# A change to a kernel

A Trainium2 kernel in raw Bass. Each change is traced through the code before it is run; then its result is given, and at the end why.

## The inputs

From the reference program:

~~~python
D_MODEL = 1024
BATCH = 1
SEQ = 512
DEPTH = 2
SB_HEAD_DIM = 64
SB_HEADS = D_MODEL // 128
SB_WIDTH = SB_HEADS * SB_HEAD_DIM
BLOCK_Q = 128
RET_HEADS = D_MODEL // 256
RET_QK_DIM = 128
RET_V_DIM = 2 * RET_QK_DIM
RET_QK_WIDTH = RET_HEADS * RET_QK_DIM
RET_V_WIDTH = RET_HEADS * RET_V_DIM
RET_CHUNK = 128
ROPE_BASE = 10000.0
SPLIT_SIZES = (SB_WIDTH, SB_WIDTH, SB_WIDTH,
               RET_QK_WIDTH, RET_QK_WIDTH, RET_V_WIDTH,
               RET_V_WIDTH,
               2 * D_MODEL)
IN_COLS = sum(SPLIT_SIZES)
SPLIT_POINTS = tuple(int(v) for v in np.cumsum(SPLIT_SIZES)[:-1])
D_FF = ((8 * D_MODEL // 3 + 127) // 128) * 128
CONV_WIDTH = 3
EPS = 1e-6
kernel_name = "hybrid_stickbreaking_retention_convffn"
_drawn_inputs = setup_inputs
def setup_inputs(seed: int = 0) -> dict:
    key = jax.random.key(seed)
    ks = jax.random.split(key, 16)
    f32 = jnp.float32
    def dense(k, shape, fan_in):
        return jax.random.normal(k, shape, f32) * fan_in ** -0.5
    def gain(k, shape):
        return 1.0 + 0.02 * jax.random.normal(k, shape, f32)
    return {
        "x": jax.random.normal(ks[0], (BATCH, SEQ, D_MODEL), f32),
        "attn_norm": gain(ks[1], (DEPTH, D_MODEL)),
        "w_in": dense(ks[2], (DEPTH, D_MODEL, IN_COLS), D_MODEL),
        "b_gate": 0.02 * jax.random.normal(ks[3], (DEPTH, 2 * D_MODEL), f32),
        "sb_w_out": dense(ks[4], (DEPTH, SB_WIDTH, D_MODEL), SB_WIDTH),
        "ret_norm": gain(ks[5], (DEPTH, RET_V_WIDTH)),
        "ret_w_out": dense(ks[6], (DEPTH, RET_V_WIDTH, D_MODEL), RET_V_WIDTH),
        "w_o": dense(ks[7], (DEPTH, D_MODEL, D_MODEL), D_MODEL),
        "ffn_norm": gain(ks[8], (DEPTH, D_MODEL)),
        "w_up": dense(ks[9], (DEPTH, D_MODEL, 2 * D_FF), D_MODEL),
        "conv_w": dense(ks[10], (DEPTH, CONV_WIDTH, D_FF), CONV_WIDTH),
        "conv_b": 0.02 * jax.random.normal(ks[11], (DEPTH, D_FF), f32),
        "w_down": dense(ks[12], (DEPTH, D_FF, D_MODEL), D_FF),
        "final_norm": gain(ks[13], (D_MODEL,)),
    }
def setup_inputs(seed=0):
    import zlib
    import numpy as np
    out = dict(_drawn_inputs(seed))
    spreads = {}
    factors = {'b_gate': 8.0, 'ret_norm': 5.769, 'ffn_norm': 2.809, 'conv_b': 3.518, 'final_norm': 2.749}
    for name, (base, spread) in spreads.items():
        noise = np.random.default_rng([zlib.crc32(name.encode()), seed]).standard_normal(out[name].shape)
        drawn = base * np.exp(spread * noise) if base else spread * noise
        out[name] = __import__('jax').numpy.asarray(drawn.astype(out[name].dtype))
    for name, factor in factors.items():
        out[name] = (out[name] * factor).astype(out[name].dtype)
    return out
~~~

## The kernel

This version passes the check below. Parts that the changes do not touch are left out, as marked.

~~~python
from contextlib import ExitStack
import concourse.bass as bass
from concourse import mybir
ALU = mybir.AluOpType
ACT = mybir.ActivationFunctionType
F32 = mybir.dt.float32
F32R = mybir.dt.float32r
BF16 = mybir.dt.bfloat16
P = 128
S = 512
D = 1024
DEPTH = 2
KT = D // P
TT = S // P
SB_HEADS = 8
SB_PAIRS = SB_HEADS // 2
RET_HEADS = 4
FT = 22
EPS = 1e-6
RING = 4
SLAB = 1024
AHEAD = 3
V_SLABS = 12
IN_UNITS = 20
# ... lines 25 to 29 left out
SLABS = DOWN0 + FT
SLOT_USES = [(SLABS - s + RING - 1) // RING for s in range(RING)]
WO_TILE = 2 * (IN_UNITS + 8)
UP_TILE = WO_TILE + 8
DOWN_TILE = UP_TILE + 2 * FT
TILES = DOWN_TILE + 8
TILE_CREDIT = 8
SLOT_CREDIT = RING
PAR_ATTN, PAR_FFN, PAR_RET, PAR_BG, PAR_CONV = 0, 8, 16, 24, 40
NPAR = PAR_CONV + 4 * FT
BLK = {0: 0, 1: 512, 3: 896, 2: 1024}
WIDTH = {c: S - P * c for c in range(TT)}
ECOLS = 1280
DECS = 2 * S + RET_HEADS
CHUNK_DECAY = [(1.0 - 2.0 ** (-5 - r)) ** P for r in range(RET_HEADS)]
QK_AT = {17 + 3 * h if h else 16: h for h in range(SB_HEADS)}
TURN_AT = {19 + 3 * h: h for h in range(SB_HEADS)}
PV_AT = {20 + 3 * h: h for h in range(SB_HEADS)}
RA_AT = {42 + 3 * r: r for r in range(RET_HEADS)}
RB_AT = {43 + 3 * r: r for r in range(RET_HEADS)}
RC_AT = {44 + 3 * r: r for r in range(RET_HEADS)}
RT_AT = {45 + 3 * r if r < RET_HEADS - 1 else 55: r for r in range(RET_HEADS)}
NORM1_AT = 3
GR_TILE, GATE_TILE = 16, 24
SILU_AT = 42
SIGMOID_AT = {46: range(0, 10), 51: range(10, 16)}
DVE_OUT = 6
EARLY = 2
def unit_at(i):
    if V_SLABS <= i < YA0 and (i - V_SLABS) % 2 == 1:
        j = (i - V_SLABS) // 2
        for kind, first, n in (("qk", 0, 4), ("rot", 4, 4), ("gr", 8, 4), ("gate", 12, 8)):
            if first <= j < first + n:
                return kind, j - first, j
    if YA0 <= i < YB0:
        return "ya", i - YA0, IN_UNITS + i - YA0
    if YB0 <= i < WO0 and (i - YB0) % 2 == 1:
        return "yb", (i - YB0) // 2, IN_UNITS + 4 + (i - YB0) // 2
    if WO0 <= i < UP0 and (i - WO0) % 2 == 1:
        return "wo", (i - WO0) // 2, IN_UNITS + 8 + (i - WO0) // 2
    return None
def trunk(nc, xt, wts, par, consts, rope, decay, out):
    with ExitStack() as ctx:
        def sem(name):
            return ctx.enter_context(nc.semaphore(name))
        at = [(nc.sbuf_base + 31) // 32 * 32]
        def sb(name, shape, dt, where=None):
            n = 1
            for s in shape[1:]:
                n *= s
            size = n * {BF16: 2, mybir.dt.uint8: 1}.get(dt, 4)
            if where is None:
                where = at[0]
                at[0] += (size + 31) // 32 * 32
            return nc.alloc_sbuf_tensor_at(name, shape, dt, offset=where)
        K = 1024
        x = sb("x", [P, KT, S], F32)
        u_hi = sb("u_hi", [P, KT, S], F32R)
        u_lo = sb("u_lo", [P, KT, S], F32R)
        w_hi = sb("w_hi", [P, RING, SLAB], F32R)
        ring_at = at[0]
        w_raw = sb("w_raw", [P, RING, SLAB], F32)
        w_lo = sb("w_lo", [P, RING, SLAB], F32R, ring_at)
        rinv = sb("rinv", [P, S], F32)
        pars = sb("pars", [P, DEPTH * NPAR + KT], F32)
# ... lines 95 to 100 left out
        rcol = sb("rcol", [P, TT], F32)
# ... lines 102 to 105 left out
        M = at[0]
        QK, VS, RQK, VR_, SG_, G_ = M, M + 16 * K, M + 32 * K, M + 48 * K, M + 64 * K, M + 80 * K
        TMP = M + 112 * K
# ... lines 109 to 129 left out
        gate = sb("gate", [P, 2 * KT, S], F32, G_)
        m_lo = sb("m_lo", [P, KT, S], F32R, G_)
        m_hi = sb("m_hi", [P, KT, S], F32R, G_ + 16 * K)
        att = sb("att", [P, ECOLS], F32, TMP)
        beta = sb("beta", [P, ECOLS], F32, G_ + 16 * K)
        sp_hi = sb("sp_hi", [P, ECOLS], F32R, G_ + 16 * K)
        sp_lo = sb("sp_lo", [P, ECOLS], F32R, TMP)
        ynorm = sb("ynorm", [P, TT, 256], F32, TMP + 5 * K)
        g_hi = sb("g_hi", [P, FT, S], F32R, M)
        g_lo = sb("g_lo", [P, FT, S], F32R, M + 44 * K)
        ca = sb("ca", [P, 2, S + 8], F32, M + 88 * K)
        cb_at = M + 88 * K + 8 * (S + 8)
        cb = sb("cb", [P, 2, S], F32, cb_at)
        cc = sb("cc", [P, 2, S], F32, cb_at + 4 * K)
        sq = sb("sq", [P, S], F32, TMP)
        ssum = sb("ssum", [P, S], F32, TMP + 2 * K)
        assert TMP + 9 * K <= nc.sbuf_usable_end, (TMP + 9 * K, nc.sbuf_usable_end)
        ps = ctx.enter_context(nc.psum_tensor("ps", [P, 8, 512], F32))
        psf = ps[:, :, :].rearrange("p b n -> p (b n)")
        E0 = 4 * 512
        s_x = [sem(f"s_x{k}") for k in range(KT)]
        s_par = sem("s_par")
        s_cst = sem("s_cst")
        s_dec = sem("s_dec")
        s_cc = sem("s_cc")
        s_land = [sem(f"s_land{s}") for s in range(RING)]
        s_hi = sem("s_hi")
        s_lo = sem("s_lo")
        s_free = sem("s_free")
        s_part = sem("s_part")
        s_tile = sem("s_tile")
        s_vt = sem("s_vt")
        s_sq = sem("s_sq")
        s_nrm = sem("s_nrm")
        s_rt = sem("s_rt")
        s_r = sem("s_r")
        s_uh = sem("s_uh")
        s_ul = sem("s_ul")
# ... lines 168 to 218 left out
        s_fin = sem("s_fin")
        s_finp = sem("s_finp")
        s_out = sem("s_out")
        s_outp = sem("s_outp")
        def pcol(l, c):
            return pars[:, bass.ds(l * NPAR + c, 1)]
        block = ctx.enter_context(nc.Block())
        @block.sync
        def _(sp):
            def load(l, slot, i):
                sp.dma_start(w_raw[:, slot, :], wts[bass.ds(l * SLABS + i, 1), :, :]
                             .rearrange("a p n -> (a p) n")).then_inc(s_land[slot], 16)
            for k in range(EARLY):
                sp.dma_start(x[:, k, :], xt[:, k, :]).then_inc(s_x[k], 16)
            for l in range(DEPTH):
                for i, need in enumerate((3, 4, 1, 2)):
                    if i == 1:
                        sp.wait_ge(s_x[EARLY - 1], 16)
                    sp.wait_ge(s_free, l * SLABS + need)
                    load(l, i, i)
                with sp.Fori(1, SLABS // RING) as r:
                    for j in range(RING):
                        sp.wait_ge(s_free, l * SLABS + r * RING + j + 1)
                        load(l, j, r * RING + j)
                for i in range(SLABS // RING * RING, SLABS):
                    sp.wait_ge(s_free, l * SLABS + i + 1)
                    load(l, i % RING, i)
            for k in range(DVE_OUT):
                sp.wait_ge(s_fin, k + 1)
                sp.dma_start(out[k], gate[:, k, :]).then_inc(s_out, 16)
            sp.wait_ge(s_out, 16 * DVE_OUT)
        @block.gpsimd
        def _(pool):
            def sum_squares(count, tile_of, tiles=KT):
                for k in range(tiles):
                    pool.wait_ge(s_x[k], 16)
                    pool.wait_ge(s_tile, tile_of(k))
                    dst = ssum if k == 0 else sq
                    if k > 0:
                        pool.wait_ge(s_sq, count + 2 * k - 1)
                    nc.gpsimd.tensor_tensor(dst[:], x[:, k, :], x[:, k, :], ALU.mult).then_inc(s_sq, 1)
                    if k > 0:
                        pool.wait_ge(s_sq, count + 2 * k)
                        nc.gpsimd.tensor_tensor(ssum[:], ssum[:], sq[:], ALU.add).then_inc(s_sq, 1)
            pool.dma_start(cst[:], consts[:, 0:3, :]).then_inc(s_cst, 16)
            pool.dma_start(gate[:, 0, 0:2 * P].rearrange("p (a b) -> p a b", a=2), consts[:, 3:5, :]).then_inc(s_cst, 16)
            pool.wait_ge(s_par, 16)
            for k in range(EARLY + 1, KT):
                pool.dma_start(x[:, k, :], xt[:, k, :]).then_inc(s_x[k], 16)
            pool.wait_ge(s_cst, 32)
            nc.gpsimd.tensor_copy(live[:], gate[:, 0, P:2 * P]).then_inc(s_cc, 1)
            nc.gpsimd.memset(mark[:], 0).then_inc(s_cc, 1)
            pool.wait_ge(s_cc, 2)
            for c in range(TT):
                nc.gpsimd.tensor_copy(mark[:, BLK[c] + WIDTH[c] - P:BLK[c] + WIDTH[c]], gate[:, 0, 0:P]).then_inc(s_cc, 1)
            for l in range(DEPTH):
                sum_squares(l * 30, lambda k: l * TILES + k + 1)
                for h in range(SB_HEADS):
                    pool.wait_ge(s_beta, l * 8 + h + 1)
                    for c in range(TT):
                        o = BLK[c] + WIDTH[c]
                        nc.gpsimd.tensor_tensor(beta[:, o - P:o], beta[:, o - P:o], live[:], ALU.mult).then_inc(s_live, 1)
                for r in range(RET_HEADS):
                    n = 4 * 2 * r + 8
                    pool.wait_ge(s_bn, l * 32 + n)
                    nc.gpsimd.tensor_tensor(rstd[:, 0, :], mv[:, :, 1], epsw, ALU.add).then_inc(s_rs, 1)
                    pool.wait_ge(s_rs, l * 8 + 2 * r + 1)
                    nc.gpsimd.tensor_tensor(rstd[:, 1, :], rstd[:, 0, :], halff, ALU.pow).then_inc(s_rs, 1)
                sum_squares(l * 30 + 15, lambda k: l * TILES + TILE_CREDIT + WO_TILE + k + 1)
            sum_squares(DEPTH * 30, lambda k: DEPTH * TILES + k + 1, 4)
            for k in (4, 5):
                pool.wait_ge(s_fsq, k - 3)
                pool.wait_ge(s_sq, DEPTH * 30 + 3 + k)
                nc.gpsimd.tensor_tensor(ssum[:], ssum[:], gate[:, KT + k, :], ALU.add).then_inc(s_sq, 1)
            pool.wait_ge(s_gx, KT - DVE_OUT)
            pool.wait_ge(s_r, DEPTH * 3 + 1)
            for k in range(DVE_OUT, KT):
                nc.gpsimd.tensor_tensor(gate[:, k, :], gate[:, k, :], rinv[:], ALU.mult).then_inc(s_finp, 1)
            for k in range(DVE_OUT, KT):
                pool.wait_ge(s_finp, k - DVE_OUT + 1)
                pool.dma_start(out[k], gate[:, k, :]).then_inc(s_outp, 16)
            pool.wait_ge(s_outp, 16 * (KT - DVE_OUT))
        @block.scalar
        def _(act):
            def split_hi(l, i, g=0):
                s = i % RING
                act.wait_ge(s_land[s], l * (16 * SLOT_USES[s]) + g * 16 + 16 * (i // RING + 1))
                nc.scalar.activation(w_hi[:, s, :], w_raw[:, s, :], ACT.Copy).then_inc(s_hi, 1)
            def slab_done(l, i, g=0):
                act.wait_ge(s_free, l * SLABS + g * 4 + (i + 1 + SLOT_CREDIT))
            def root(l, n):
                act.wait_ge(s_cst, 32)
                act.wait_ge(s_nrm, l * 3 + n + 1)
                if n == 0:
                    nc.scalar.activation(rcol[:], ps[:, 2, 0:TT], ACT.Sqrt, bias=epsf, scale=1.0 / D).then_inc(s_rt, 1)
                else:
                    nc.scalar.activation(rinv[:], ps[:, 3 if n == 1 else 4, :], ACT.Sqrt, bias=epsf,
                                         scale=1.0 / D).then_inc(s_rt, 1)
            act.dma_start(pars[:], par).then_inc(s_par, 16)
            act.wait_ge(s_par, 16)
            def u_high(k, gain):
                nc.scalar.activation(u_hi[:, k, :], x[:, k, :], ACT.Copy, scale=gain).then_inc(s_uh, 1)
            def o_high(l, h):
                b, p = 64 * (h % 2), h // 2
                act.wait_ge(s_os, l * 8 + h + 1)
                nc.scalar.activation(osb[b:b + 64, p, 0, :], otmp[b:b + 64, :], ACT.Copy).then_inc(s_oh, 1)
            for k in range(EARLY):
                act.wait_ge(s_x[k], 16)
                u_high(k, pars[:, PAR_ATTN + k:PAR_ATTN + k + 1])
            act.dma_start(x[:, EARLY, :], xt[:, EARLY, :]).then_inc(s_x[EARLY], 16)
            for l in range(DEPTH):
                split_hi(l, 0)
                for k in range(EARLY, KT):
                    act.wait_ge(s_x[k], 16)
                    act.wait_ge(s_tile, l * TILES + k + 1)
                    u_high(k, pcol(l, PAR_ATTN + k))
                    if k - EARLY + 1 < AHEAD:
                        split_hi(l, k - EARLY + 1)
                act.dma_start(cs[:], rope).then_inc(s_cs, 16)
                for i in range(UP0):
                    if i == NORM1_AT:
                        root(l, 0)
                        root(l, 1)
                    if i in (3, 7, 11):
                        g = i // 4
                        slab_done(l, i)
                        if g == 0:
                            act.wait_ge(s_r, l * 3 + 1)
                        for tt in range(TT):
                            bank = (0 if g == 1 else 4) + tt
# ... lines 349 to 351 left out
                            else:
                                dst = v_r[:, 2 * g - 2:2 * g, tt, :]
                                src = ps[:, bank, :].rearrange("p (h e) -> p h e", h=2)
                            nc.scalar.activation(dst, src, ACT.Copy, scale=rcol[:, tt:tt + 1]).then_inc(s_vt, 1)
                    if i in TURN_AT:
                        h = TURN_AT[i]
                        act.wait_ge(s_turn, l * 8 + h + 1)
                        nc.scalar.activation(sp_hi[:], psf[:, E0:E0 + ECOLS], ACT.Copy).then_inc(s_ah, 1)
                    if i in PV_AT:
                        h = PV_AT[i]
                        b, p = 64 * (h % 2), h // 2
                        act.wait_ge(s_pv, l * 8 + h + 1)
                        nc.scalar.activation(otmp[b:b + 64, :], ps[64 - b:128 - b, 7, :], ACT.Copy).then_inc(s_ot, 1)
                        if h == SB_HEADS - 1:
                            act.dma_start(dec[:], decay).then_inc(s_dec, 16)
# ... lines 367 to 373 left out
                    if i in RB_AT:
                        r = RB_AT[i]
                        act.wait_ge(s_kv, l * 4 + r + 1)
                        nc.scalar.activation(state[:, 0, :], ps[:, 5, 0:256], ACT.Copy).then_inc(s_st1, 1)
                    if i in RT_AT:
                        r = RT_AT[i]
                        for e in range(2):
                            act.wait_ge(s_of, l * 8 + 2 * r + e + 1 + 1)
                            nc.scalar.activation(or_hi[:, 2 * r + e, :], sg[:, 2 * r + e, :], ACT.Copy).then_inc(s_orh, 1)
                    u = unit_at(i)
                    if u:
                        kind, j, n = u
                        for t in range(2):
                            if kind == "qk":
                                hi, p = (q2, k2)[j % 2], 2 * (j // 2) + t
                                act.wait_ge(s_tile, l * TILES + TILE_CREDIT + 2 * n + t + 1)
                                for b in (0, 64):
                                    nc.scalar.activation(hi[b:b + 64, 2 * p + b // 64, :], qk_tmp[b:b + 64, t, :], ACT.Copy).then_inc(s_qh, 1)
                            if kind == "yb":
                                act.wait_ge(s_m, l * 8 + 2 * j + t + 1)
                                nc.scalar.activation(m_hi[:, 2 * j + t, :], gate[:, 2 * j + t, :], ACT.Copy).then_inc(s_mh, 1)
                            if kind == "wo":
                                act.wait_ge(s_tile, l * TILES + TILE_CREDIT + 2 * n + t + 1)
                                u_high(2 * j + t, pcol(l, PAR_FFN + 2 * j + t))
                        if kind == "qk" and j % 2 == 0:
                            act.wait_ge(s_qh, l * 16 + 4 * j + 4)
                            for b in (0, 64):
                                heads = q2[:, 2 * j:2 * j + 4, :].rearrange("p (t e) s -> p t e s", e=2)[:, :, b // 64, :]
                                act.dma_start(heads[64 - b:128 - b].bitcast(F32), heads[b:b + 64].bitcast(F32)).then_inc(s_qd[j // 2], 16)
# ... lines 403 to 410 left out
                    if i == SILU_AT:
                        for k in range(KT):
                            act.wait_ge(s_tile, l * TILES + TILE_CREDIT + GR_TILE + k + 1)
                            nc.scalar.activation(sg[:, k, :], sg[:, k, :], ACT.Silu).then_inc(s_gr, 1)
                    if i in SIGMOID_AT:
                        for k in SIGMOID_AT[i]:
                            act.wait_ge(s_tile, l * TILES + TILE_CREDIT + GATE_TILE + k + 1)
                            nc.scalar.activation(gate[:, k, :], gate[:, k, :], ACT.Sigmoid,
                                                 bias=pcol(l, PAR_BG + k)).then_inc(s_gate, 1)
                root(l, 2)
                with act.Fori(0, FT // 2) as g:
                    for j in range(4):
                        split_hi(l, UP0 + j + AHEAD, g)
                        if j % 2 == 1:
# ... lines 425 to 433 left out
                            act.wait_ge(s_gf, l * FT + g * 2 + (h + 1))
                            nc.scalar.activation(g_hi[:, bass.ds(f, 1), :], cb[:, h:h + 1, :], ACT.Copy).then_inc(s_gh, 1)
                for i in range(DOWN0, SLABS):
                    if i + AHEAD < SLABS:
                        split_hi(l, i + AHEAD)
                    if i == DOWN0 + 10 and l + 1 < DEPTH:
                        for k in range(EARLY):
                            act.wait_ge(s_tile, l * TILES + TILE_CREDIT + DOWN_TILE + k + 1)
                            u_high(k, pcol(l + 1, PAR_ATTN + k))
            for k in range(4, KT):
                act.wait_ge(s_tile, DEPTH * TILES + k + 1)
                nc.scalar.activation(gate[:, KT + k, :], x[:, k, :], ACT.Square).then_inc(s_fsq, 1)
            act.wait_ge(s_nrm, DEPTH * 3 + 1)
            nc.scalar.activation(rinv[:], ps[:, 4, :], ACT.Sqrt, bias=epsf, scale=1.0 / D).then_inc(s_rt, 1)
        @block.vector
        def _(dve):
            def split_lo(l, i, g=0):
                s = i % RING
                dve.wait_ge(s_hi, l * SLABS + g * 4 + (i + 1))
                nc.vector.tensor_tensor(w_lo[:, s, :], w_raw[:, s, :], w_hi[:, s, :].bitcast(F32), ALU.subtract).then_inc(s_lo, 1)
            def slab_done(l, i, g=0):
                dve.wait_ge(s_free, l * SLABS + g * 4 + (i + 1 + SLOT_CREDIT))
            def u_low(count, k, gain):
                dve.wait_ge(s_uh, count + k + 1)
                nc.vector.scalar_tensor_tensor(out=u_lo[:, k, :], in0=x[:, k, :], scalar=gain, in1=u_hi[:, k, :].bitcast(F32),
                                               op0=ALU.mult, op1=ALU.subtract).then_inc(s_ul, 1)
            def o_low(l, h):
                b, p = 64 * (h % 2), h // 2
                dve.wait_ge(s_oh, l * 8 + h + 1)
                nc.vector.tensor_tensor(osb[b:b + 64, p, 1, :], otmp[b:b + 64, :], osb[b:b + 64, p, 0, :].bitcast(F32),
                                        ALU.subtract).then_inc(s_ol, 1)
            def last_tile(l):
                dve.wait_ge(s_free, l * SLABS + SLOT_CREDIT)
                nc.vector.tensor_tensor(x[:, KT - 1, :], x[:, KT - 1, :], ps[:, 3, :], ALU.add).then_inc(s_tile, 1)
            nc.vector.sem_inc(s_tile, TILE_CREDIT)
            nc.vector.sem_inc(s_ol, 1)
            nc.vector.sem_inc(s_of, 1)
            nc.vector.sem_inc(s_gl, 1)
            dve.wait_ge(s_par, 16)
            for k in range(EARLY):
                dve.wait_ge(s_x[k], 16)
                u_low(0, k, pars[:, PAR_ATTN + k:PAR_ATTN + k + 1])
            for l in range(DEPTH):
                split_lo(l, 0)
                for k in range(EARLY, KT):
                    dve.wait_ge(s_x[k], 16)
                    if k == KT - 1 and l > 0:
                        last_tile(l)
                    u_low(l * 16, k, pcol(l, PAR_ATTN + k))
                    if k - EARLY + 1 < AHEAD:
                        split_lo(l, k - EARLY + 1)
                for i in range(UP0):
                    if i == NORM1_AT:
                        dve.wait_ge(s_rt, l * 3 + 1)
                        nc.vector.reciprocal(rcol[:], rcol[:]).then_inc(s_r, 1)
                        dve.wait_ge(s_rt, l * 3 + 2)
                        nc.vector.reciprocal(rinv[:], rinv[:]).then_inc(s_r, 1)
                        dve.wait_ge(s_r, l * 3 + 2)
                        dve.wait_ge(s_cs, l * 16 + 16)
                        for a in range(2):
                            nc.vector.tensor_tensor(cs[:, a, :], cs[:, a, :], rinv[:], ALU.mult).then_inc(s_csr, 1)
                    if i == 3:
                        for tt in range(TT):
                            dve.wait_ge(s_vt, l * 12 + tt + 1)
                            src = ps[:, 4 + tt, :].rearrange("p (h e) -> p h e", h=SB_HEADS)
                            nc.vector.scalar_tensor_tensor(out=v2[:, tt, :, 1, :], in0=src, scalar=rcol[:, tt:tt + 1],
                                                           in1=v2[:, tt, :, 0, :].bitcast(F32), op0=ALU.mult,
                                                           op1=ALU.subtract).then_inc(s_vl, 1)
                    if i in TURN_AT:
                        dve.wait_ge(s_ah, l * 8 + TURN_AT[i] + 1)
                        nc.vector.tensor_tensor(sp_lo[:], psf[:, E0:E0 + ECOLS], sp_hi[:].bitcast(F32), ALU.subtract).then_inc(s_al, 1)
                    if i in PV_AT:
                        h = PV_AT[i]
                        b, p = 64 * (h % 2), h // 2
                        dve.wait_ge(s_ot, l * 8 + h + 1)
                        nc.vector.tensor_tensor(otmp[b:b + 64, :], ps[b:b + 64, 7, :], otmp[b:b + 64, :], ALU.add).then_inc(s_os, 1)
                        if h == SB_HEADS - 1:
                            o_low(l, h)
                    if i in RT_AT:
# ... lines 513 to 515 left out
                        for e in range(2):
                            k = 2 * r + e
                            nc.vector.scalar_tensor_tensor(out=sg[:, k, :], in0=ps[:, 6 + e, :], scalar=pcol(l, PAR_RET + k),
                                                           in1=sg[:, k, :], op0=ALU.mult, op1=ALU.mult).then_inc(s_of, 1)
                        for e in range(2):
                            k = 2 * r + e
# ... lines 522 to 687 left out
        def _(pe):
            def slab_ready(l, i, g=0):
                pe.wait_ge(s_lo, l * SLABS + g * 4 + (i + 1))
            def three(dst, a_hi, a_lo, b_hi, b_lo, start, stop):
                nc.tensor.matmul(dst, a_hi, b_hi, start=start, stop=False)
                nc.tensor.matmul(dst, a_hi, b_lo, start=False, stop=False)
                return nc.tensor.matmul(dst, a_lo, b_hi, start=False, stop=stop)
            def unit_tail(slot, r_hi, r_lo, k0, pair):
                for t in range(2):
                    for kk in range(4):
                        c = kk * 256 + t * P
                        mm = three(ps[:, 2 * pair + t, :], w_hi[:, slot, c:c + P], w_lo[:, slot, c:c + P],
                                   r_hi[:, k0 + kk, :], r_lo[:, k0 + kk, :], False, kk == 3)
                    mm.then_inc(s_part if t == 0 else s_free, 1)
            def unit_slab(slot, r_hi, r_lo, k0, first, last, pair, before_k=None, before_tile=None):
                for kk in range(4):
                    if before_k:
                        before_k(k0 + kk)
                    for t in range(2):
                        if kk == 0 and first:
                            before_tile(t)
                        c = kk * 256 + t * P
                        mm = three(ps[:, 2 * pair + t, :], w_hi[:, slot, c:c + P], w_lo[:, slot, c:c + P],
                                   r_hi[:, k0 + kk, :], r_lo[:, k0 + kk, :], first and kk == 0, last and kk == 3)
                mm.then_inc(s_free, 1)
            def v_slab(slot, k0, first, last, quad, before_k, before_tile):
                for kk in range(2):
                    before_k(k0 + kk)
                    for tt in range(TT):
                        if kk == 0 and first:
                            before_tile(tt)
                        c = kk * 512
                        mm = three(ps[:, 4 * quad + tt, :], u_hi[:, k0 + kk, tt * P:(tt + 1) * P], u_lo[:, k0 + kk, tt * P:(tt + 1) * P],
                                   w_hi[:, slot, c:c + 512], w_lo[:, slot, c:c + 512], first and kk == 0, last and kk == 1)
                mm.then_inc(s_free, 1)
            def scores(l, h):
                b, p = 64 * (h % 2), h // 2
                pe.wait_ge(s_ql, l * 16 + (6, 8, 14, 16)[p])
                pe.wait_ge(s_qd[p // 2], l * 32 + 32)
                if h == 0:
                    pe.wait_ge(s_vt, l * 12 + 12)
                for c in (0, 1, 3, 2):
                    t = TT - 1 - c
                    nc.tensor.matmul(psf[:, E0 + BLK[c]:E0 + BLK[c] + WIDTH[c]], q2[:, h, t * P:(t + 1) * P],
                                     k2[:, h, 0:WIDTH[c]], start=(c != 3), stop=False, skip_group_check=True)
                for c in (0, 1, 3, 2):
                    t = TT - 1 - c
                    mm = nc.tensor.matmul(psf[:, E0 + BLK[c]:E0 + BLK[c] + WIDTH[c]], q_lo[b:b + 64, p, t * P:(t + 1) * P],
                                          k2[b:b + 64, h, 0:WIDTH[c]], start=False, stop=(c != 1), skip_group_check=True)
                mm.then_inc(s_qk, 1)
            def turn(l, h):
                pe.wait_ge(s_a, l * 8 + h + 1)
                for c in (0, 1, 3, 2):
                    for t in range(c, TT):
                        o = E0 + BLK[c] + (t - c) * P
                        a = BLK[TT - 1 - t] + c * P
                        mm = nc.tensor.transpose(psf[:, o:o + P], beta[:, a:a + P], idf)
                mm.then_inc(s_turn, 1)
            def weigh(l, h):
                pe.wait_ge(s_al, l * 8 + h + 1)
                if h > 0:
                    pe.wait_ge(s_os, l * 8 + h)
                pe.wait_ge(s_vt, l * 12 + 12)
                for c in range(TT):
                    for n, a_part in enumerate((sp_hi, sp_lo)):
                        mm = nc.tensor.matmul(ps[:, 7, c * P:S], v2[:, c, h, :, :],
                                              a_part[:, BLK[c]:BLK[c] + WIDTH[c]], start=(c == 0 and n == 0),
                                              stop=(c == TT - 1 and n == 1), skip_group_check=True)
                mm.then_inc(s_pv, 1)
            def ret_scores(l, r):
                for c in range(TT - 1):
                    mm = nc.tensor.transpose(ps[:, 5, c * P:(c + 1) * P], qk_r[:, r, 1, c * P:(c + 1) * P], idf)
                mm.then_inc(s_kt, 1)
                for c in range(TT):
                    mm = nc.tensor.matmul(ps[:, 4, c * P:(c + 1) * P], qk_r[:, r, 1, c * P:(c + 1) * P],
                                          qk_r[:, r, 0, c * P:(c + 1) * P], start=True, stop=True)
                mm.then_inc(s_s, 1)
            def ret_inner(l, r):
                pe.wait_ge(s_sd, l * 4 + r + 1)
                pe.wait_ge(s_ktc, l * 4 + r + 1)
                for c in range(TT - 1):
                    mm = nc.tensor.matmul(ps[:, 5, c * 256:c * 256 + 256] if c < 2 else ps[:, 4, 0:256], k_t[:, c, :],
                                          v_r[:, r, c, :], start=True, stop=True)
                mm.then_inc(s_kv, 1)
                for j in range(TT):
                    nc.tensor.matmul(ps[:, 6 + j // 2, (j % 2) * 256:(j % 2) * 256 + 256], att[:, j * P:(j + 1) * P],
                                     v_r[:, r, j, :], start=(j % 2 == 0), stop=(j == 0), skip_group_check=True)
            def ret_cross(l, r):
                pe.wait_ge(s_qx, l * 4 + r + 1)
                pe.wait_ge(s_st, l * 8 + 2 * r + 2)
                for j in range(1, TT):
                    mm = nc.tensor.matmul(ps[:, 6 + j // 2, (j % 2) * 256:(j % 2) * 256 + 256], q_x[:, j - 1, :],
                                          state[:, j - 1, :], start=False, stop=True, skip_group_check=True)
                mm.then_inc(s_o, 1)
            nc.tensor.sem_inc(s_free, SLOT_CREDIT)
            for l in range(DEPTH):
                for i in range(UP0):
                    slab_ready(l, i)
                    slot = i % RING
                    if i < V_SLABS:
                        g, q = i // 4, i % 4
                        def operand(k):
                            if g == 0:
                                pe.wait_ge(s_ul, l * 16 + k + 1)
                        def bank_free(tt):
                            if g == 0:
                                pe.wait_ge(s_tile, l * TILES + tt + 1)
                            elif g == 1:
                                pe.wait_ge(s_tile, l * TILES + 4 + tt + 1)
                                if tt == 2:
                                    pe.wait_ge(s_rt, l * 3 + 1)
                                if tt == 3:
                                    pe.wait_ge(s_rt, l * 3 + 2)
                            else:
                                pe.wait_ge(s_vl, l * 4 + tt + 1)
                        v_slab(slot, 2 * q, q == 0, q == 3, 0 if g == 1 else 1, operand, bank_free)
                    elif i < YA0:
                        j, half = (i - V_SLABS) // 2, (i - V_SLABS) % 2
                        def bank_free(t):
                            if j < 2:
                                pe.wait_ge(s_vt, l * 12 + 4 + 2 * j + t + 1)
                            else:
                                pe.wait_ge(s_tile, l * TILES + TILE_CREDIT + 2 * (j - 2) + t + 1)
                        unit_slab(slot, u_hi, u_lo, 4 * half, half == 0, half == 1, j % 2, None, bank_free)
                    else:
# ... lines 813 to 819 left out
                        def bank_free(t):
                            pe.wait_ge(s_tile, l * TILES + TILE_CREDIT + 2 * (n - 2) + t + 1)
                        def operand(k):
                            if i < YB0:
                                pe.wait_ge(s_ol, l * 8 + 8 + 1)
                            elif i < WO0:
                                pe.wait_ge(s_orl, l * 8 + k + 1)
                            else:
                                pe.wait_ge(s_ml, l * 8 + k + 1)
# ... lines 829 to 871 left out
                        def bank_free(t):
                            pe.wait_ge(s_tile, l * TILES + g * 4 + (TILE_CREDIT + UP_TILE + 2 * (h - 2) + t + 1))
                        def operand(k):
                            if first:
                                pe.wait_ge(s_ul, l * 16 + 8 + k + 1)
# ... lines 877 to 912 left out
def kernel(x, attn_norm, w_in, b_gate, sb_w_out, ret_norm, ret_w_out, w_o,
# ... lines 914 to 918 left out
    def unit_slabs(w):
        k, n = w.shape
        return w.reshape(k // 512, 4, P, n // 256, 256).transpose(3, 0, 2, 1, 4).reshape(-1, P, SLAB)
    def group_slabs(w):
        k, n = w.shape
        return w.reshape(k // 256, 2, P, n // 512, 512).transpose(3, 0, 2, 1, 4).reshape(-1, P, SLAB)
    def cols(v):
        return np.asarray(v).reshape(-1, P).T
    slabs, pars = [], []
# ... lines 928 to 970 left out
    aps = [nc.dram_tensor(n, a.shape, mybir.dt.from_np(a.dtype), kind="ExternalInput").ap() for n, a in arrays.items()]
    out = nc.dram_tensor("out", (KT, P, S), F32, kind="ExternalOutput").ap()
# ... lines 973 to 977 left out
~~~

## The check

Each version is built for the chip and then run in the instruction-level simulator with its race detector on. The run must end, and the outputs must be finite and agree with the reference within bounds. A version can fail by a data race, a semaphore race, a deadlock, NaN or inf, wrong values, a read of memory that it has not written, or a refusal by the build. The simulator fills memory that was never written with NaN and refuses most reads of bytes that still belong to an earlier tile.

## Change 1, to the kernel above

~~~diff
--- before.py
+++ after.py
@@ -55,6 +55,8 @@
 SIGMOID_AT = {46: range(0, 10), 51: range(10, 16)}
 DVE_OUT = 6
 EARLY = 2
+HALF = SLAB // 2
+WARM_UP = 8
 def unit_at(i):
     if V_SLABS <= i < YA0 and (i - V_SLABS) % 2 == 1:
         j = (i - V_SLABS) // 2
@@ -141,6 +143,8 @@
         cb_at = M + 88 * K + 8 * (S + 8)
         cb = sb("cb", [P, 2, S], F32, cb_at)
         cc = sb("cc", [P, 2, S], F32, cb_at + 4 * K)
+        warm_f = sb("warm_f", [P, 256], F32, TMP + 5 * K)
+        warm = sb("warm", [P, 512], BF16, TMP + 5 * K)
         sq = sb("sq", [P, S], F32, TMP)
         ssum = sb("ssum", [P, S], F32, TMP + 2 * K)
         assert TMP + 9 * K <= nc.sbuf_usable_end, (TMP + 9 * K, nc.sbuf_usable_end)
@@ -152,6 +156,12 @@
         s_cst = sem("s_cst")
         s_dec = sem("s_dec")
         s_cc = sem("s_cc")
+        s_warm = sem("s_warm")
+        s_head = sem("s_head")
+        s_head_hi = sem("s_head_hi")
+        s_head_lo = sem("s_head_lo")
+        s_u0 = sem("s_u0")
+        s_first = sem("s_first")
         s_land = [sem(f"s_land{s}") for s in range(RING)]
         s_hi = sem("s_hi")
         s_lo = sem("s_lo")
@@ -228,14 +238,21 @@
             def load(l, slot, i):
                 sp.dma_start(w_raw[:, slot, :], wts[bass.ds(l * SLABS + i, 1), :, :]
                              .rearrange("a p n -> (a p) n")).then_inc(s_land[slot], 16)
-            for k in range(EARLY):
+            def load_x(k):
                 sp.dma_start(x[:, k, :], xt[:, k, :]).then_inc(s_x[k], 16)
+            load_x(0)
+            sp.dma_start(w_raw[:, 0, 0:HALF], wts[0, :, 0:HALF]).then_inc(s_head, 16)
+            load_x(1)
+            sp.dma_start(w_raw[:, 0, HALF:SLAB], wts[0, :, HALF:SLAB]).then_inc(s_land[0], 16)
+            for i in range(1, RING):
+                load(0, i, i)
+                load_x(2 * i)
+                load_x(2 * i + 1)
             for l in range(DEPTH):
                 for i, need in enumerate((3, 4, 1, 2)):
-                    if i == 1:
-                        sp.wait_ge(s_x[EARLY - 1], 16)
-                    sp.wait_ge(s_free, l * SLABS + need)
-                    load(l, i, i)
+                    if l > 0:
+                        sp.wait_ge(s_free, l * SLABS + need)
+                        load(l, i, i)
                 with sp.Fori(1, SLABS // RING) as r:
                     for j in range(RING):
                         sp.wait_ge(s_free, l * SLABS + r * RING + j + 1)
@@ -260,11 +277,15 @@
                     if k > 0:
                         pool.wait_ge(s_sq, count + 2 * k)
                         nc.gpsimd.tensor_tensor(ssum[:], ssum[:], sq[:], ALU.add).then_inc(s_sq, 1)
+            pool.wait_ge(s_x[3], 16)
             pool.dma_start(cst[:], consts[:, 0:3, :]).then_inc(s_cst, 16)
             pool.dma_start(gate[:, 0, 0:2 * P].rearrange("p (a b) -> p a b", a=2), consts[:, 3:5, :]).then_inc(s_cst, 16)
-            pool.wait_ge(s_par, 16)
-            for k in range(EARLY + 1, KT):
-                pool.dma_start(x[:, k, :], xt[:, k, :]).then_inc(s_x[k], 16)
+            for k in range(1, KT):
+                pool.wait_ge(s_first, k + 1)
+                if k > 1:
+                    pool.wait_ge(s_sq, k - 1)
+                nc.gpsimd.tensor_tensor(ssum[:], gate[:, KT, :] if k == 1 else ssum[:], gate[:, KT + k, :],
+                                        ALU.add).then_inc(s_sq, 1 if k < KT - 1 else 9)
             pool.wait_ge(s_cst, 32)
             nc.gpsimd.tensor_copy(live[:], gate[:, 0, P:2 * P]).then_inc(s_cc, 1)
             nc.gpsimd.memset(mark[:], 0).then_inc(s_cc, 1)
@@ -272,7 +293,8 @@
             for c in range(TT):
                 nc.gpsimd.tensor_copy(mark[:, BLK[c] + WIDTH[c] - P:BLK[c] + WIDTH[c]], gate[:, 0, 0:P]).then_inc(s_cc, 1)
             for l in range(DEPTH):
-                sum_squares(l * 30, lambda k: l * TILES + k + 1)
+                if l > 0:
+                    sum_squares(l * 30, lambda k: l * TILES + k + 1)
                 for h in range(SB_HEADS):
                     pool.wait_ge(s_beta, l * 8 + h + 1)
                     for c in range(TT):
@@ -315,25 +337,43 @@
                     nc.scalar.activation(rinv[:], ps[:, 3 if n == 1 else 4, :], ACT.Sqrt, bias=epsf,
                                          scale=1.0 / D).then_inc(s_rt, 1)
             act.dma_start(pars[:], par).then_inc(s_par, 16)
-            act.wait_ge(s_par, 16)
+            act.wait_ge(s_warm, 1)
+            nc.scalar.activation(rcol[:, 0:1], warm_f[:, 0:1], ACT.Sqrt)
             def u_high(k, gain):
                 nc.scalar.activation(u_hi[:, k, :], x[:, k, :], ACT.Copy, scale=gain).then_inc(s_uh, 1)
             def o_high(l, h):
                 b, p = 64 * (h % 2), h // 2
                 act.wait_ge(s_os, l * 8 + h + 1)
                 nc.scalar.activation(osb[b:b + 64, p, 0, :], otmp[b:b + 64, :], ACT.Copy).then_inc(s_oh, 1)
-            for k in range(EARLY):
-                act.wait_ge(s_x[k], 16)
-                u_high(k, pars[:, PAR_ATTN + k:PAR_ATTN + k + 1])
-            act.dma_start(x[:, EARLY, :], xt[:, EARLY, :]).then_inc(s_x[EARLY], 16)
+            def square(k):
+                nc.scalar.activation(gate[:, KT + k, :], x[:, k, :], ACT.Square).then_inc(s_first, 1)
+            act.wait_ge(s_head, 16)
+            nc.scalar.activation(w_hi[:, 0, 0:HALF], w_raw[:, 0, 0:HALF], ACT.Copy).then_inc(s_head_hi, 1)
+            act.wait_ge(s_par, 16)
+            act.wait_ge(s_x[1], 16)
+            u_high(1, pars[:, PAR_ATTN + 1:PAR_ATTN + 2])
+            act.wait_ge(s_land[0], 16)
+            nc.scalar.activation(w_hi[:, 0, HALF:SLAB], w_raw[:, 0, HALF:SLAB], ACT.Copy).then_inc(s_hi, 1)
+            act.wait_ge(s_x[0], 16)
             for l in range(DEPTH):
-                split_hi(l, 0)
-                for k in range(EARLY, KT):
-                    act.wait_ge(s_x[k], 16)
-                    act.wait_ge(s_tile, l * TILES + k + 1)
-                    u_high(k, pcol(l, PAR_ATTN + k))
-                    if k - EARLY + 1 < AHEAD:
-                        split_hi(l, k - EARLY + 1)
+                if l == 0:
+                    for i in range(1, RING):
+                        if i < AHEAD:
+                            split_hi(l, i)
+                        for k in (2 * i, 2 * i + 1):
+                            act.wait_ge(s_x[k], 16)
+                            u_high(k, pcol(l, PAR_ATTN + k))
+                        for k in (2 * i - 2, 2 * i - 1):
+                            square(k)
+                    for k in (KT - 2, KT - 1):
+                        square(k)
+                else:
+                    split_hi(l, 0)
+                    for k in range(EARLY, KT):
+                        act.wait_ge(s_tile, l * TILES + k + 1)
+                        u_high(k, pcol(l, PAR_ATTN + k))
+                        if k - EARLY + 1 < AHEAD:
+                            split_hi(l, k - EARLY + 1)
                 act.dma_start(cs[:], rope).then_inc(s_cs, 16)
                 for i in range(UP0):
                     if i == NORM1_AT:
@@ -465,23 +505,42 @@
             def last_tile(l):
                 dve.wait_ge(s_free, l * SLABS + SLOT_CREDIT)
                 nc.vector.tensor_tensor(x[:, KT - 1, :], x[:, KT - 1, :], ps[:, 3, :], ALU.add).then_inc(s_tile, 1)
+            nc.vector.memset(warm_f[:], 0.0).then_inc(s_warm, 1)
             nc.vector.sem_inc(s_tile, TILE_CREDIT)
             nc.vector.sem_inc(s_ol, 1)
             nc.vector.sem_inc(s_of, 1)
             nc.vector.sem_inc(s_gl, 1)
+            nc.vector.sem_inc(s_uh, 1)
             dve.wait_ge(s_par, 16)
-            for k in range(EARLY):
-                dve.wait_ge(s_x[k], 16)
-                u_low(0, k, pars[:, PAR_ATTN + k:PAR_ATTN + k + 1])
+            dve.wait_ge(s_x[0], 16)
+            gain0 = pars[:, PAR_ATTN:PAR_ATTN + 1]
+            nc.vector.tensor_scalar(u_hi[:, 0, :], x[:, 0, :], gain0, None, ALU.mult).then_inc(s_u0, 1)
+            dve.wait_ge(s_u0, 1)
+            u_low(0, 0, gain0)
+            dve.wait_ge(s_head_hi, 1)
+            nc.vector.tensor_tensor(w_lo[:, 0, 0:HALF], w_raw[:, 0, 0:HALF], w_hi[:, 0, 0:HALF].bitcast(F32),
+                                    ALU.subtract).then_inc(s_head_lo, 1)
+            dve.wait_ge(s_x[1], 16)
+            u_low(0, 1, pars[:, PAR_ATTN + 1:PAR_ATTN + 2])
+            dve.wait_ge(s_hi, 1)
+            nc.vector.tensor_tensor(w_lo[:, 0, HALF:SLAB], w_raw[:, 0, HALF:SLAB], w_hi[:, 0, HALF:SLAB].bitcast(F32),
+                                    ALU.subtract).then_inc(s_lo, 1)
             for l in range(DEPTH):
-                split_lo(l, 0)
-                for k in range(EARLY, KT):
-                    dve.wait_ge(s_x[k], 16)
-                    if k == KT - 1 and l > 0:
-                        last_tile(l)
-                    u_low(l * 16, k, pcol(l, PAR_ATTN + k))
-                    if k - EARLY + 1 < AHEAD:
-                        split_lo(l, k - EARLY + 1)
+                if l == 0:
+                    for i in range(1, RING):
+                        if i < AHEAD:
+                            split_lo(l, i)
+                        for k in (2 * i, 2 * i + 1):
+                            dve.wait_ge(s_x[k], 16)
+                            u_low(l * 16, k, pcol(l, PAR_ATTN + k))
+                else:
+                    split_lo(l, 0)
+                    for k in range(EARLY, KT):
+                        if k == KT - 1:
+                            last_tile(l)
+                        u_low(l * 16, k, pcol(l, PAR_ATTN + k))
+                        if k - EARLY + 1 < AHEAD:
+                            split_lo(l, k - EARLY + 1)
                 for i in range(UP0):
                     if i == NORM1_AT:
                         dve.wait_ge(s_rt, l * 3 + 1)
@@ -720,6 +779,21 @@
                         mm = three(ps[:, 4 * quad + tt, :], u_hi[:, k0 + kk, tt * P:(tt + 1) * P], u_lo[:, k0 + kk, tt * P:(tt + 1) * P],
                                    w_hi[:, slot, c:c + 512], w_lo[:, slot, c:c + 512], first and kk == 0, last and kk == 1)
                 mm.then_inc(s_free, 1)
+            def head_slab():
+                for part, need in (("hi", s_head_hi), ("u", s_ul), ("w", s_head_lo)):
+                    pe.wait_ge(need, 1)
+                    if part == "hi":
+                        pe.wait_ge(s_u0, 1)
+                    a, b = (u_lo if part == "u" else u_hi), (w_lo if part == "w" else w_hi)
+                    for tt in range(TT):
+                        nc.tensor.matmul(ps[:, 4 + tt, :], a[:, 0, tt * P:(tt + 1) * P], b[:, 0, 0:HALF],
+                                         start=(part == "hi"), stop=False)
+                slab_ready(0, 0)
+                pe.wait_ge(s_ul, 2)
+                for tt in range(TT):
+                    mm = three(ps[:, 4 + tt, :], u_hi[:, 1, tt * P:(tt + 1) * P], u_lo[:, 1, tt * P:(tt + 1) * P],
+                               w_hi[:, 0, HALF:SLAB], w_lo[:, 0, HALF:SLAB], False, False)
+                mm.then_inc(s_free, 1)
             def scores(l, h):
                 b, p = 64 * (h % 2), h // 2
                 pe.wait_ge(s_ql, l * 16 + (6, 8, 14, 16)[p])
@@ -780,8 +854,14 @@
                                           state[:, j - 1, :], start=False, stop=True, skip_group_check=True)
                 mm.then_inc(s_o, 1)
             nc.tensor.sem_inc(s_free, SLOT_CREDIT)
+            pe.wait_ge(s_warm, 1)
+            for _ in range(WARM_UP):
+                nc.tensor.matmul(ps[:, 7, :], warm[:, 0:P], warm[:], start=True, stop=True)
+            head_slab()
             for l in range(DEPTH):
                 for i in range(UP0):
+                    if l == 0 and i == 0:
+                        continue
                     slab_ready(l, i)
                     slot = i % RING
                     if i < V_SLABS:
~~~

### Trace

1. The hunks, in order.
 - `HALF`=512 and `WARM_UP`=8 are added.
 - `warm_f` and `warm` (1024 B a partition each) share bytes at TMP+5K.
 - Six semaphores are added.
 - SP loads slab 0 in two halves (`s_head`, then `s_land[0]`), all of x and slabs 1 to 3, without waits.
 - Pool waits `s_x[3]`, loads constants, then adds squares held in `gate[:, KT+k]` into `ssum`. Layer 0's `sum_squares` goes.
 - ACT gets a warm Sqrt into `rcol[:, 0:1]`, split halves of slab 0, u_high 1 to 7, and eight squares.
 - DVE gets the memset, a credit on `s_uh`, `u_hi[:, 0]` by `tensor_scalar`, and split halves.
 - PE gets eight warm matmuls into bank 7 and `head_slab` in place of slab 0.

2. Memory of `warm`. TMP+5K to TMP+6K lies inside `ynorm` (TMP+5K to 9K), clear of `att` (ends at TMP+5K), `sq` and `ssum` (end at TMP+4K). The assert already covers TMP+9K. `warm` holds 512 × 2 = 1024 B and `warm_f` 256 × 4 = 1024 B, so the zero memset writes every byte read. PE waits `s_warm`, and so does ACT. PE reads these bytes before its first `s_free` from slab 0, so later retention work follows them. Lines 109 to 129, with other aliases, are left out.

3. Slab 0 loads. Head half goes to `s_head`, second half to `s_land[0]` once, 16. The next use of slot 0 is slab 4, where `split_hi` wants 16*(4//4+1)=32: the second increment. SP's `Fori` at r=1, j=0 wants `s_free` 5, which is the credit 4 plus slab 0, supplied by `head_slab`'s last `mm.then_inc(s_free, 1)`. The dropped `s_free` waits wanted at most 4, which the credit alone met. Layer 1 keeps its `s_free` waits. x indices: 0, 1, then 2i and 2i+1 for i=1..3, all eight.

4. Can the in-place split of a half race? DVE writes `w_lo[:, 0, 0:HALF]` over `w_raw`'s first half after `s_head_hi`, so ACT's read is finished. The DMA and ACT meanwhile use bytes of the second half. DVE's second half waits `s_hi` 1, which only ACT's second copy gives. `s_hi` and `s_lo` then count slabs 1 and 2 (i < AHEAD), total 3, as in the old loop at k=2 and 3.

5. `s_uh` counts. DVE gives 1, ACT gives 1 for k=1..7: 8, as `l * 16` demands with the FFN's 8. DVE's `sem_inc` and ACT's `u_high(1)` are unordered: is the wait at 1 ambiguous? `u_low(0, 0)` comes after DVE's own increment in its program, so the wait is already met, and the data are guarded by `dve.wait_ge(s_u0, 1)`. For k=1 the wait is 2: DVE's one plus ACT's first, nothing else could supply it. For k=7 it is 8, all of them. No wait passes early. A checker that objects to two engines incrementing one semaphore would object here; that residue stays.

6. `head_slab`. Part "hi" waits `s_head_hi` and `s_u0`; "u" waits `s_ul` 1; "w" waits `s_head_lo`. The products are u_hi·w_hi, u_lo·w_hi, u_hi·w_lo, the three of `three`. `start` is true once per bank 4 to 7. The k=1 half waits `slab_ready(0, 0)` and `s_ul` 2, whose chain passes through `s_uh` 2, so `u_hi[:, 1]` is written. Slab 1 is q=1, so `first` is False; q=3 stops. The skipped `bank_free` wanted `s_tile` up to 4, given by TILE_CREDIT 8. Bank 7's warm result is zero and is overwritten by the `start` matmul; the Trainium skill says matmuls start and complete in program order.

7. Operand legality. `tensor_scalar` reads SBUF x and a [P,1] fp32 scalar and writes F32R, like `scalar_tensor_tensor` beside it. `u_lo` is x*gain minus whatever rounded value went into `u_hi`, so the engine change does not harm the split. The warm matmul is bf16 with 128 by 512 operands, one bank.

8. Squares. ACT runs squares 0,1 at i=1 (after x[0] and x[1] waits), 2,3 at i=2, 4,5 at i=3, then 6,7; each x was waited for before. They sit in gate rows 8 to 15, G_+16K to 32K, apart from Pool's constants in row 0. Pool at k=1 waits `s_first` 2 and adds rows 8 and 9; at k=4 waits 5 and `s_sq` 3; at k=7 waits 8 and `s_sq` 6. Increments: 6 ones plus 9 give 15, equal to 1+2*7. The FFN call starts at count 15 and waits 16 after its first product: consistent.

9. Is `then_inc(s_sq, 1 if k < KT - 1 else 9)` legal? The Trainium skill's key constraints say compute semaphores increment by 1. Printed precedents above 1 are DMA increments and the separate `sem_inc`. Nothing printed shows the builder refusing an amount of 9 on an engine instruction, nor accepting it. It remains open.

10. Moved order on Pool. The copies out of `gate[:, 0]` into `live` and `mark` used to precede layer 0's `s_sq` increments; now they follow them. Does anything still hold off an overwrite of gate row 0? The gate units start at slab 12+2*12+1=37, while heads start at 16, and each head's `s_live` follows these Pool copies; head 0's PV is at slab 20. The lines waiting `s_live` and `s_cc` are left out, but the printed `s_cc` counting to 6 and `s_live` protocol give an order. A left-out alias at G_ written earlier cannot be excluded.

11. Squares against `beta` at G_+16K. Pool's last square read precedes `s_sq` 15. The PE line that waits on `s_sq` is left out; the chain `s_nrm`, `s_rt`, `rinv`, `cs` then precedes beta.

12. Warm Sqrt writes `rcol[:, 0:1]` with no increment. The next write is `root(l, 0)` on ACT. The Trainium skill calls ACT's queue strict FIFO, which is an issue order. Between them ACT's own later counted instructions lead, through PE and Pool, back to `s_nrm`, and DVE reads `rcol` only after `s_rt`. Sqrt of 0 is finite.

13. Deadlock. SP waits on nothing initially. Pool's `s_x[3]` comes from SP; ACT needs only DMA, `s_warm` and later `s_nrm`; Pool needs ACT's squares, which precede ACT's `root`. `s_cst` 32 is issued by Pool before it waits on squares. No cycle. Removed Pool `s_par` is covered through `s_first`, since ACT waits `s_par` first.

14. Weighing. No printed line gives a certain failure. The remaining doubts, in the order met, are the increment of 9 at the build, the shared `s_uh`, and Pool's later reads of gate row 0. The riskiest new access is PE's read of `u_hi[:, 0]`, closed by `pe.wait_ge(s_u0, 1)`. The version is expected to pass.

Verdict before the run: it passes the check (chance of passing: 70 in 100).

### Result

The version read memory that it had not written, or went out of bounds.

~~~text
RuntimeError: Attempt to read data for sbuf tensor warm_97 (id: 54) accessed memory that's potentially conflicting with
  - warm_f_96 (line 86, 
~~~

## Trying a fix

The cut message says that a read of the sbuf tensor warm_97 touches memory potentially conflicting with warm_f_96; line 86 belongs to the entry for warm_f_96. `warm_f` and `warm` both start at TMP+5K and span 1024 bytes. The only write is `nc.vector.memset(warm_f[:], 0.0)`, after which the warm-up matmuls read `warm[:, 0:P]` and `warm[:]`. The bytes still belong to `warm_f`; step 2 counted bytes but not the owner. The added `warm_f` line and its memset set this off. A repair must write and read through one tensor. Keeping `warm` leaves the matmul operands alone; the Sqrt can read its BF16 zero. The other printed aliases are written before being read. Step 5's residue can be removed too: ACT's first `s_uh` increment is ordered neither after DVE's credit nor after the wait for 1. The credit therefore goes before the memset that gives `s_warm`.

~~~diff
--- before.py
+++ after.py
@@ -144,5 +144,4 @@
         cb = sb("cb", [P, 2, S], F32, cb_at)
         cc = sb("cc", [P, 2, S], F32, cb_at + 4 * K)
-        warm_f = sb("warm_f", [P, 256], F32, TMP + 5 * K)
         warm = sb("warm", [P, 512], BF16, TMP + 5 * K)
         sq = sb("sq", [P, S], F32, TMP)
@@ -339,5 +338,5 @@
             act.dma_start(pars[:], par).then_inc(s_par, 16)
             act.wait_ge(s_warm, 1)
-            nc.scalar.activation(rcol[:, 0:1], warm_f[:, 0:1], ACT.Sqrt)
+            nc.scalar.activation(rcol[:, 0:1], warm[:, 0:1], ACT.Sqrt)
             def u_high(k, gain):
                 nc.scalar.activation(u_hi[:, k, :], x[:, k, :], ACT.Copy, scale=gain).then_inc(s_uh, 1)
@@ -506,10 +505,10 @@
                 dve.wait_ge(s_free, l * SLABS + SLOT_CREDIT)
                 nc.vector.tensor_tensor(x[:, KT - 1, :], x[:, KT - 1, :], ps[:, 3, :], ALU.add).then_inc(s_tile, 1)
-            nc.vector.memset(warm_f[:], 0.0).then_inc(s_warm, 1)
+            nc.vector.sem_inc(s_uh, 1)
+            nc.vector.memset(warm[:], 0.0).then_inc(s_warm, 1)
             nc.vector.sem_inc(s_tile, TILE_CREDIT)
             nc.vector.sem_inc(s_ol, 1)
             nc.vector.sem_inc(s_of, 1)
             nc.vector.sem_inc(s_gl, 1)
-            nc.vector.sem_inc(s_uh, 1)
             dve.wait_ge(s_par, 16)
             dve.wait_ge(s_x[0], 16)
~~~

The memset now writes all 512 BF16 columns of `warm`, the same tensor that PE and ACT read after `s_warm`, so no other owner remains. ACT's increments of `s_uh` now follow DVE's credit through `s_warm`, and the total stays 8. No space is added. The risks left are the increment of 9 on `s_sq`, an alias in the left-out lines, and the uncounted warm Sqrt into `rcol`. A pass is more likely than not. Chance of passing: 77 in 100.

The patched version failed with a data race.

~~~text
RaceCondition: Single-core race (core 0)
WRITE(k2_66) without proper synchronization with prior op READ(gate_83) which is Pool instruction #15, but this WRITE is only synchronized with Pool instructions through #14.
Prior Instruction I-254 :  PL TensorCopy wait:S[s_cst]>=32 out=[dt.bfloat16@live_59_set:[[128, 128], [1, 128]]] in=[dt.float32@gate_83_set+128:[[8192, 128], [1, 128]]]  update:S[s_cc]++1
Current Instruction I-644 : ACT Activation wait:S[s_tile]>=11 out=[dt.float32r@k2_66_set:[[4096, 64], [1, 512]]] in=[dt.float32@qk_tmp_68_set:[[1024, 64], [1, 512]], 0, 1, 0] func=ActivationFunctionType.Copy  update:S[s_qh]++1
~~~

### A second try, on top of the first

The run no longer reports `warm`; that fault is gone, and another now shows. ACT's I-644 writes `k2_66` after `s_tile` 11. Its bytes evidently overlap `gate_83`, whose columns from 128 Pool's I-254 copies into `live` as Pool instruction #15. ACT is synchronized with Pool only through #14, likely the last addition, k=7, which raises `s_sq` to 15. Step 10 left this open, looking to `s_live` and the later gate units, but the qk unit writes `k2` before the heads. The change set this off by placing the additions ahead of `pool.wait_ge(s_cst, 32)`, where `sum_squares` used to follow the copies. The `mark` copies read the same row and have the same fault. A repair must put all five reads before the last `s_sq` increment. Moving the additions after them restores that order with no new semaphore.

~~~diff
--- before.py
+++ after.py
@@ -280,4 +280,10 @@
             pool.dma_start(cst[:], consts[:, 0:3, :]).then_inc(s_cst, 16)
             pool.dma_start(gate[:, 0, 0:2 * P].rearrange("p (a b) -> p a b", a=2), consts[:, 3:5, :]).then_inc(s_cst, 16)
+            pool.wait_ge(s_cst, 32)
+            nc.gpsimd.tensor_copy(live[:], gate[:, 0, P:2 * P]).then_inc(s_cc, 1)
+            nc.gpsimd.memset(mark[:], 0).then_inc(s_cc, 1)
+            pool.wait_ge(s_cc, 2)
+            for c in range(TT):
+                nc.gpsimd.tensor_copy(mark[:, BLK[c] + WIDTH[c] - P:BLK[c] + WIDTH[c]], gate[:, 0, 0:P]).then_inc(s_cc, 1)
             for k in range(1, KT):
                 pool.wait_ge(s_first, k + 1)
@@ -286,10 +292,4 @@
                 nc.gpsimd.tensor_tensor(ssum[:], gate[:, KT, :] if k == 1 else ssum[:], gate[:, KT + k, :],
                                         ALU.add).then_inc(s_sq, 1 if k < KT - 1 else 9)
-            pool.wait_ge(s_cst, 32)
-            nc.gpsimd.tensor_copy(live[:], gate[:, 0, P:2 * P]).then_inc(s_cc, 1)
-            nc.gpsimd.memset(mark[:], 0).then_inc(s_cc, 1)
-            pool.wait_ge(s_cc, 2)
-            for c in range(TT):
-                nc.gpsimd.tensor_copy(mark[:, BLK[c] + WIDTH[c] - P:BLK[c] + WIDTH[c]], gate[:, 0, 0:P]).then_inc(s_cc, 1)
             for l in range(DEPTH):
                 if l > 0:
~~~

All five reads of gate row 0 now precede the additions, so whatever waits for `s_sq` 15 also follows them, as in the version before the change. The counts of `s_cc` and `s_sq` are unchanged. The copies wait only on `s_cst` and `s_cc`, which need nothing from the squares, so no cycle appears. What remains is a further fault behind this one, such as an alias of gate rows 8 to 15 or wrong values; a pass is likely. Chance of passing: 84 in 100.

The patched version passed the check.

The pass confirms that one tensor name and the restored Pool order, together with the moved `s_uh` credit, suffice; the patched version was not run on a chip. The single name only satisfies the simulator's record of owners, since the same zero bytes are written and read as before; the restored order on Pool removes a real race. It gives up the additions' start ahead of the constants. "A repair must put all five reads before the last `s_sq` increment" is too strong: ACT could wait for `s_cc` 6 before the `k2` copies. No run tested the moved `s_uh` credit alone.

## Why change 1 failed

The rule that decides the first fault is in the stated check: most reads of bytes that still belong to an earlier tile are refused. Before the change neither warm tensor existed.

The second fault has an ordinary rule: a write needs a chain of waits or explicit drains that includes every earlier read of its bytes by another engine. A semaphore raised by a Pool compute instruction speaks for the compute that Pool did before that increment, not for what comes after it. Before the change the `s_sq` increments came after the reads of gate row 0, so the chain that starts at the last of them covered those reads.

A chip would not be harmed by the first read. 256 fp32 zeros and 512 bf16 zeros are the same 1024 zero bytes; the Trainium skill's VectorE page treats zero memsets of differing dtype over the same bytes as equal. `pe.wait_ge(s_warm, 1)` orders the memset before the read. Neither version was run on a chip.

The trace in hindsight. Step 2 stopped short. Its "so the zero memset writes every byte read" is true of the bytes, but it assumed that byte coverage and a semaphore suffice. The check also asks under which tensor the bytes were written. A search for a write through `warm` would have shown none before the PE read.

The older alias does not excuse this one: `w_lo` shares `ring_at` with `w_raw`, but DVE writes `w_lo` under its own name, and PE waits `s_lo`, or `s_head_lo` for slab 0's first half, before reading it. Where the same bytes are merely retyped, the kernel uses `.bitcast(F32)` on one tensor.

Step 10 asked the right question and stopped too early. It took the gate units at slab 37 as the first overwrite and leaned on left-out lines for the order, while allowing for a left-out alias written earlier. The second run shows such an alias in `k2`, which the qk unit of slab 15 writes. The allocation of `k2` is left out, but the reordering on Pool is printed: after it, the last `s_sq` increment no longer covered the copies.

Step 14 consequently said that no printed line gives a certain failure, and it ranked the read of `u_hi[:, 0]` as riskiest, though that buffer has a write under its own name and `s_u0`. The increment of 9 from step 9 is still in the patched version, so it did not fail this check. Two engines may raise one semaphore, but unless the wait is already met by increments that the waiter knows of, an increment that it did not count and that could supply it must be ordered after that wait or after the increments that it counted. In the change as made, ACT's first `s_uh` increment was ordered after neither DVE's credit nor DVE's wait for 1, but that wait was already met by DVE's own increment. The first run ended at the read of `warm`, and in the second the credit had already moved ahead of the memset, so neither run speaks for the old order. That pass settles nothing about the chip. The recounts of `s_sq` (6 + 9 = 15) and `s_free` (4 + 1 = 5) hold.

To carry over. When a change allocates a second tensor at the offset of another, check that each name is written under that name before it is read. Equal bytes and a correct semaphore do not satisfy a simulator that tracks which tensor owns the bytes. When a change moves reads behind an increment, check every later write of those bytes that relied on it.
